# A change to a kernel

A Trainium2 kernel in raw Bass. Each change is traced through the code before it is run; then its result is given, and at the end why.

## The inputs

From the reference program:

~~~python
D_MODEL = 1024
BATCH = 1
SEQ = 256
DEPTH = 1
HEAD_DIM = 64
SWA_HEADS = 8
SWA_KV_HEADS = 2
SWA_WINDOW = 128
SWA_BLOCK = 128
RNN_WIDTH = D_MODEL
RNN_BLOCKS = 16
RNN_BLOCK_WIDTH = RNN_WIDTH // RNN_BLOCKS
RNN_CONV = 4
RGLRU_C = 8.0
MOBA_HEADS = 8
MOBA_BLOCK = 256
MOBA_TOPK = 3
NUM_BUCKETS = 32
MAX_DISTANCE = 2048
D_FF = 2816
FFN_CONV = 3
RMS_EPS = 1e-6
NEG_INF = -1e30
N_BRANCH = 3
SWA_Q = SWA_HEADS * HEAD_DIM
SWA_KV = SWA_KV_HEADS * HEAD_DIM
MOBA_W = MOBA_HEADS * HEAD_DIM
IN_WIDTHS = (SWA_Q, SWA_KV, SWA_KV, RNN_WIDTH, RNN_WIDTH, MOBA_W, MOBA_W, MOBA_W, N_BRANCH * D_MODEL)
IN_OFFSETS = tuple(sum(IN_WIDTHS[:i + 1]) for i in range(len(IN_WIDTHS) - 1))
D_IN = sum(IN_WIDTHS)
D_MIX = SWA_Q + RNN_WIDTH + MOBA_W
DEPTH_2 = 2
CHUNK = 64
MEM_LEN = 256
HEAD_GROUP = 64
A_WIDTH = 384
B_WIDTH = 320
C_WIDTH = 320
MIX_WIDTH = A_WIDTH + B_WIDTH + C_WIDTH
N_MIX_GROUPS = MIX_WIDTH // HEAD_GROUP
C_GROUPS = C_WIDTH // HEAD_GROUP
A_KERNEL = 31
X_HEADS = 4
def setup_inputs(seed=0):
    out = dict(first_inputs(seed))
    for name, value in second_inputs(seed + 1).items():
        if name != "x":
            out[name + "_2"] = value
    return out
def setup_inputs(seed=0):
    import zlib
    import numpy as np
    out = dict(_drawn_inputs(seed))
    spreads = {}
    factors = {'norm_mix': 2.819,
     'qnorm_a': 4.773,
     'knorm_a': 8.0,
     'sinks': 5.302,
     'rnn_conv_b': 4.051,
     'rnn_gate_a_b': 8.0,
     'rnn_gate_x_b': 8.0,
     'qnorm_c': 6.119,
     'knorm_c': 8.0,
     'ffn_conv_b': 4.348,
     'ln_a_g_2': 3.002,
     'ln_a_b_2': 3.082,
     'ln_c_g_2': 3.085,
     'ln_c_b_2': 4.079,
     'norm_x_g_2': 7.356,
     'norm_mem_g_2': 4.947,
     'norm_final_g_2': 8.449,
     'norm_ffn_g_2': 3.677}
    for name, (base, spread) in spreads.items():
        noise = np.random.default_rng([zlib.crc32(name.encode()), seed]).standard_normal(out[name].shape)
        drawn = base * np.exp(spread * noise) if base else spread * noise
        out[name] = __import__('jax').numpy.asarray(drawn.astype(out[name].dtype))
    for name, factor in factors.items():
        out[name] = (out[name] * factor).astype(out[name].dtype)
    return out
~~~

## The kernel

This version passes the check below. Parts that the changes do not touch are left out, as marked.

~~~python
from contextlib import ExitStack
import numpy as np
import concourse.bass as bass
from concourse import mybir
ALU = mybir.AluOpType
ACT = mybir.ActivationFunctionType
F32 = mybir.dt.float32
F32R = mybir.dt.float32r
U32 = mybir.dt.uint32
I32 = mybir.dt.int32
AX_X = mybir.AxisListType.X
P = 128
T = 256
TB = T // P
D = 1024
DC = D // P
HD = 64
NHEAD = 16
# ... lines 19 to 27 left out
SLOT = 2048
RAW = 6
# ... lines 30 to 35 stand in the diff
A_VAL, A_GATE, B_GATE, C_GATE, B_IN, C_U, C_V = 0, 384, 768, 1088, 1408, 1728, 2048
VEC = [("b_mod", 48), ("norm_mix", 8), ("norm_ffn", 8), ("rnn_conv_w", 32), ("rnn_conv_b", 8),
# ... lines 38 to 62 left out
NORM = {"mix": 0, "ffn": 1, "mix0": 2, "x0": 3, "ffn0": 4, "mix1": 5, "x1": 6, "ffn1": 7}
# ... lines 64 to 70 left out
def plan(w):
# ... lines 72 to 86 left out
    def modulator(n=1):
        for _ in range(n):
            j = next(mods)
            dense("mod", w["w_mod"][0], [(j * 256, 256)], None)
    modulator(7)
    for j in range(4):
        dense("xr", w_in, [(XR + j * 256, 256)], "act")
        modulator(j == 0)
# ... lines 95 to 106 left out
    for i in range(12):
        j, b = divmod(i, 3)
        dense("g", w_in, [(GL + b * D + j * 256, 256)], "act")
        modulator(i > 0)
    wb = w["w_branch"][0]
    for j in range(4):
        dense("branch_b", wb, [(j * 256, 256)], "dve", k0=4)
        modulator(j == 0)
        dense("branch_a", wb, [(j * 256, 256)], "dve", kchunks=4)
    for j in range(4):
# ... lines 117 to 127 stand in the diff
            dense(f"mixa{l}", wi, [(A_VAL + t * P, P), (A_GATE + t * P, P)], "dve")
        dense(f"mix_bg{l}", wi, [(B_GATE, 256)], "act")
# ... lines 130 to 152 left out
def build_program(nc, w, onehot, out, bias_dram):
    groups = plan(w)
    first_slot, at = [], 0
    for _, slots, _ in groups:
        first_slot.append(at)
        at += len(slots)
    n_dense = at
    stage_groups = {}
# ... lines 161 to 164 left out
    for g, (_, _, reader) in enumerate(groups):
        if reader:
            count[reader] += 1
            reads_at[g] = count[reader]
# ... lines 169 to 176 stand in the diff
            if reader is None:
                plain_no[n] = len(plain_no)
# ... lines 179 to 198 stand in the diff
            return ctx.enter_context(nc.sbuf_tensor(name, shape, dt))
        sems = {}
        def sem(name):
            if name not in sems:
                sems[name] = ctx.enter_context(nc.semaphore(name))
            return sems[name]
        raw = sb("raw", [P, RAW, SLOT])
# ... lines 206 to 212 left out
        oph = sb("oph", [P, 24, T], F32R)
        opl = sb("opl", [P, 24, T], F32R)
        work = sb("work", [P, DC, T])
        arena = sb("arena", [P, 5888])
# ... lines 217 to 221 left out
        cact = sb("cact", [P, DC])
        rt = sb("rt", [P, T])
        ident = sb("ident", [P, P])
        ones = sb("ones", [P, P])
# ... lines 226 to 230 left out
        pair = ctx.enter_context(nc.psum_tensor("pair", [P, PAIRS, 2, 512], F32))
        misc = ctx.enter_context(nc.psum_tensor("misc", [P, 4, 512], F32))
        banks = pair[:, :, :, :].rearrange("p a b c -> p (a b) c")
# ... lines 234 to 243 left out
        def aview(at, *shape):
            size = int(np.prod(shape))
            v = arena[:, at:at + size]
# ... lines 247 to 253 left out
        oh = arena[0:32, 2048:2048 + T]
        relb = arena[0:32, 2400:2400 + NHEAD]
        brow = arena[0:NHEAD, 2560:2560 + 512]
# ... lines 257 to 262 left out
                 work[:, 2:4, :].rearrange("p a b -> p (a b)")[:, 0:384]]
        pt_buf = [work[:, 4:6, :].rearrange("p a b -> p (a b)")[:, 0:384],
# ... lines 265 to 270 stand in the diff
        xrp = spare[:, 0:DC * (T + 3)].rearrange("p (c t) -> p c t", c=DC)
        gw = spare[:, 2072:3096].rearrange("p (k c d) -> p k c d", k=2, c=DC)
# ... lines 273 to 298 left out
        m_sq = oph[:, 0:8, :].rearrange("p a b -> p (a b)").rearrange("p (i d) -> p i d", i=TB)
        queries, keys_at = [b[:, 0:8, :] for b in (oph, opl)], [b[:, 8:16, :] for b in (oph, opl)]
        values_at = [b[:, 16:24, :].rearrange("p a b -> p (a b)").rearrange("p (i d) -> p i d", i=TB) for b in (oph, opl)]
# ... lines 302 to 308 left out
        ohf, olf = oph[:, :, :].rearrange("p a b -> p (a b)"), opl[:, :, :].rearrange("p a b -> p (a b)")
# ... lines 310 to 316 left out
            return misc[:, (0, 1, 3, 2, 3, 2, 3)[t // 2], (t % 2) * T:(t % 2 + 1) * T]
        def att_bank(i):
# ... lines 319 to 324 stand in the diff
            return 1 if j == 0 else 6 * j - 1
        @block.sync
        def _(sp):
            sp.dma_start(x_tok, w["x"][0].rearrange("(i p) d -> p i d", p=P)).then_inc(sem("x_landed"), 16)
            sp.dma_start(cact[:], w["c"][0].rearrange("(k p) -> p k", p=P),
                         allow_slow_non_contiguous=True).then_inc(sem("c_landed"), 16)
# ... lines 331 to 340 stand in the diff
                            sp.wait_ge(sem("mod_summed"), dve_no[j] + 1)
                    dst = raw[:, raw_of(n), :].rearrange("p (c m) -> p c m", m=256)
                    for src, c0, nc_, col, width, at_ in parts:
                        sp.dma_start(dst[:, c0:c0 + nc_, at_:at_ + width],
                                     src.rearrange("(c p) m -> p c m", p=P)[:, :, col:col + width])\
                          .then_inc(sem(f"landed{raw_of(n)}"), 16)
# ... lines 347 to 356 left out
            def load(E, e, k):
                r = moe_raw(k)
                sp.wait_ge(sem("lo_ready"), E * MOE_SLOTS + (n_split + k - RAW + 1))
                src, width = source(e, k % MOE_SLOTS)
                sp.dma_start(raw[:, r, :].rearrange("p (c m) -> p c m", m=width), src).then_inc(sem(f"landed{r}"), 16)
            def moe_pass(p):
                with sp.Fori(0, NE - 1) as e:
# ... lines 364 to 374 left out
            sp.wait_ge(sem("overflow_known"), 1)
# ... lines 376 to 378 left out
            sp.wait_ge(sem("out_written"), 16 * TB)
        @block.gpsimd
        def _(pool):
# ... lines 382 to 392 left out
            def vector_loads():
                pool.wait_ge(sem("rows_cleared"), 1)
                for name, rows in VEC:
# ... lines 396 to 415 left out
                    elif len(flat.shape) == 2:
# ... lines 417 to 428 left out
                pool.dma_start(sinks[:], bass.AP(w["sinks"].tensor, 0, [[0, P], [1, 8]])).then_inc(sem("table_landed"), 16)
# ... lines 430 to 441 left out
            pool.wait_ge(sem("mod_direct"), 1)
            pool.wait_ge(sem("mod_summed"), 1)
            pool.memset(xrp[:, :, 0:3], 0.0).then_inc(sem("xr_padded"), 1)
            for k, name in enumerate(("rnn_gate_a_w", "rnn_gate_x_w")):
                for half in range(2):
# ... lines 447 to 460 stand in the diff
                pool.memset(prod[:, :, 0:2], 0.0).then_inc(sem("mix_padded"), 1)
                pool.wait_ge(sem("h_lo"), DC * (NORM[f"mix{l}"] + 1))
# ... lines 463 to 469 left out
                for k in range(3):
                    for half in range(2):
# ... lines 472 to 474 left out
                        pool.dma_start(gb[64 * half:64 * half + 64, k, :],
                                       bass.AP(w["gmlp_b_2"].tensor, (l * 5 + g) * P, [[0, 64], [1, P]]))\
# ... lines 477 to 488 left out
        def _(act):
            st = {"hi": 0}
            def ahead(i):
                while st["hi"] <= min(i, n_split - 1):
                    i_, n = st["hi"], slot_of[st["hi"]]
                    st["hi"] += 1
                    act.wait_ge(sem(f"landed{raw_of(n)}"), landed_at[n])
                    if i_ >= SPLIT:
                        act.wait_ge(sem("slot_used"), i_ - SPLIT + 1)
                    size = size_of[n]
                    act.copy(whi[:, i_ % SPLIT, 0:size], raw[:, raw_of(n), 0:size]).then_inc(sem("hi_ready"), 1)
            def ahead_of(g, n=2):
                ahead(split_no[first_slot[g]] + n)
            def group(g):
                last = first_slot[g] + len(groups[g][1]) - 1
                ahead(split_no[last] + 2)
                act.wait_ge(sem("slot_used"), split_no[last] + 1)
                return pair[:, pair_seq[g] % PAIRS, :, 0:T]
            def norm(name, src, after, shift=None):
                k = NORM[name]
                for j in range(4):
                    g = stage_groups[after][j]
                    ahead(split_no[first_slot[g]] + len(groups[g][1]) + 1)
                    act.wait_ge(sem("dve_read"), reads_at[g])
                    act.activation(work[:, 2 * j:2 * j + 2, :], src[:, 2 * j:2 * j + 2, :], ACT.Square).then_inc(sem("sq_ready"), 1)
                act.wait_ge(sem("squares_summed"), SUMS.index(name) + 1)
# ... lines 515 to 518 left out
            def high(name, shift=None):
                k = NORM[name]
                for c in range(DC):
                    act.wait_ge(sem("h_scaled"), DC * k + c + 1)
                    if shift is None:
                        act.copy(hh[:, c], work[:, c]).then_inc(sem("h_hi"), 1)
# ... lines 525 to 528 left out
            act.activation(cact[:], cact[:], ACT.Silu).then_inc(sem("c_ready"), 1)
            for j in range(4):
                act.wait_ge(sem("x_turned"), j + 1)
                act.copy(xT[:, 2 * j:2 * j + 2, :], banks[:, j, :].rearrange("p (c t) -> p c t", c=2)).then_inc(sem("x_copied"), 1)
                act.wait_ge(sem("x_copied"), j + 1)
# ... lines 534 to 540 stand in the diff
            act.activation(rt[:], misc[:, 0, 0:T], ACT.Sqrt, bias=consts[:, 0:1], scale=1.0 / D)\
                .then_inc(sem("root_ready"), 1)
            row_copy(2)
            ahead_of(stage_groups["xr"][0], 0)
            row_copy(3)
            high("mix", shift=0)
            ahead_of(stage_groups["xr"][0], 2)
# ... lines 548 to 552 left out
            def split_group(g):
                ahead_of(g)
                act.wait_ge(sem("slot_used"), split_no[first_slot[g]] + 1)
# ... lines 556 to 563 left out
            for j, g in enumerate(stage_groups["xr"]):
                ps = split_group(g)
                act.copy(xrp[:, 2 * j:2 * j + 2, 3:3 + T], ps).then_inc(sem("act_read"), 1)
            for j, g in enumerate(stage_groups["yr"]):
                ps = split_group(g)
                act.copy(yg[:, 2 * j:2 * j + 2, :], ps).then_inc(sem("act_read"), 1)
# ... lines 570 to 590 left out
            def hidden_out(half):
                act.wait_ge(sem("rnn_ob"), half + 1)
                act.copy(oph[:, 4 + 4 * half:8 + 4 * half, :], work[:, 4 * half:4 * half + 4, :]).then_inc(sem("rnn_ob_hi"), 1)
            tiles = [("qa", qa), ("ka", ka), ("qc", qc), ("kc", kc)]
            act.wait_ge(sem("bands_stored"), 16)
            i = 0
            for stage, dst in tiles:
                for j, g in enumerate(stage_groups[stage]):
# ... lines 599 to 606 left out
                    act.copy(dst[:, 2 * j:2 * j + 2, :], ps).then_inc(sem("act_read"), 1)
# ... lines 608 to 612 left out
            for j, g in enumerate(stage_groups["va"]):
                ps = split_group(g)
                act.copy(va, ps[:, :, 0:P]).then_inc(sem("act_read"), 1)
# ... lines 616 to 618 left out
            def values_out(j):
                ps = split_group(stage_groups["vc"][j])
                act.copy(vc[:, :, j * 256:(j + 1) * 256], ps).then_inc(sem("act_read"), 1)
# ... lines 622 to 630 left out
            def turned(h):
# ... lines 632 to 634 left out
                act.copy(pt_buf[h % 2], misc[:, 2, 0:384]).then_inc(sem("att_pt_sb"), 1)
            def out_high(i):
                act.wait_ge(sem("att_o"), 2 * i + 2)
                chunk = i if i < 4 else 8 + i
                act.copy(oph[:, chunk], att_bank(i)).then_inc(sem("att_out_hi"), 1)
            def gate(i):
                ps = split_group(stage_groups["g"][i])
                act.activation(g_tanh(*divmod(i, 3)), ps, ACT.Tanh, scale=0.5).then_inc(sem("act_read"), 1)
# ... lines 643 to 645 left out
            for h in range(NHEAD):
                if h + 1 < NHEAD:
# ... lines 648 to 653 left out
                ahead_of(beside[h], 2 if h < 12 else 3)
# ... lines 655 to 657 left out
            for j in range(4):
                ahead_of(stage_groups["branch_c"][j])
# ... lines 660 to 665 stand in the diff
                if j < FC:
                    ps = group(ups[j])
# ... lines 668 to 676 left out
                if j >= 2:
                    act.wait_ge(sem("u_ready"), j - 1)
                    act.copy(oph[:, j - 2], uf[:, (j - 2) % 3]).then_inc(sem("u_hi"), 1)
            for l in range(2):
                norm(f"mix{l}", xT, ("down", "down2")[l])
# ... lines 682 to 693 left out
                act.copy(y8[:, 3:5, :], ps).then_inc(sem("act_read"), 1)
                ps = group(stage_groups[f"mix_bgcg{l}"][0])
                act.copy(y8[0:64, 5, :], ps[0:64, 0]).then_inc(sem("mix_bg2"), 1)
                act.copy(cg[:, 2, :], ps[:, 1]).then_inc(sem("act_read"), 1)
                ps = group(stage_groups[f"mix_cg{l}"][0])
                act.copy(cg[:, 0:2, :], ps).then_inc(sem("act_read"), 1)
# ... lines 700 to 712 left out
                def keys(j):
                    ps = group(stage_groups[f"xk{l}"][j])
                    act.copy(keys_at[0][:, 2 * j:2 * j + 2, :], ps).then_inc(sem("kvq_hi"), 1)
                def values(j):
                    ps = group(stage_groups[f"xv{l}"][j])
                    act.copy(values_at[0][:, :, j * 256:(j + 1) * 256], ps).then_inc(sem("kvq_hi"), 1)
# ... lines 719 to 721 left out
                act.wait_ge(sem("squares_summed"), SUMS.index(f"v{l}") + 1)
                act.activation(rt[:], misc[:, 1, 0:T], ACT.Sqrt, bias=consts[:, 0:1], scale=1.0 / 320).then_inc(sem("root_ready"), 1)
                keys(1)
                for i in range(TB):
                    act.wait_ge(sem("v_turned"), 2 * l + i + 1)
                    act.copy(vtok[:, i, :], misc[:, 2 + i, 0:384]).then_inc(sem("spatial_ready"), 1)
                keys(2)
                act.wait_ge(sem("ws_turned"), l + 1)
                act.copy(wst[:, 0:4, :], misc[:, 0, :].rearrange("p (g j) -> p g j", g=4)).then_inc(sem("spatial_ready"), 1)
                act.copy(wst[:, 4, :], misc[:, 1, 0:P]).then_inc(sem("spatial_ready"), 1)
# ... lines 732 to 735 left out
                act.wait_ge(sem("squares_summed"), SUMS.index(f"a{l}") + 1)
# ... lines 737 to 745 left out
                act.wait_ge(sem("squares_summed"), SUMS.index(f"y{l}") + 1)
# ... lines 747 to 749 left out
                for c in range(DC):
                    act.wait_ge(sem("y_scaled"), DC * l + c + 1)
                    act.copy(hh[:, c], work[:, c]).then_inc(sem("y_hi"), 1)
                values(3)
                norm(f"x{l}", xT, f"mixout{l}")
                for j, g in enumerate(stage_groups[f"xq{l}"]):
                    ps = group(g)
                    act.copy(queries[0][:, 2 * j:2 * j + 2, :], ps).then_inc(sem("kvq_hi"), 1)
# ... lines 758 to 766 left out
                def x_out(h):
                    act.wait_ge(sem("x_o"), 4 * l + h + 1)
                    act.copy(hh[:, 2 * h:2 * h + 2, :], x_bank(l, h).rearrange("p (a b) -> p a b", a=2)).then_inc(sem("xo_hi"), 1)
# ... lines 770 to 781 left out
                if l == 0:
                    ups2 = stage_groups["up2"]
                    for j in range(FC + 1):
# ... lines 785 to 789 left out
                        if j >= 1:
                            act.wait_ge(sem("dve_read"), reads_at[ups2[j - 1]])
                            act.copy(oph[:, j - 1], uf[:, (j - 1) % 3]).then_inc(sem("u2_hi"), 1)
            ahead(n_split - 1)
            for q in range(4):
# ... lines 795 to 798 left out
                act.copy(hn_tok[:, q // 2, (q % 2) * 512:(q % 2 + 1) * 512], banks[:, q, :]).then_inc(sem("hn_tok"), 1)
            def moe_hi(E, k):
                r, q = moe_raw(k), (n_split + k) % SPLIT
                act.wait_ge(sem(f"landed{r}"), E * (16 * JE) + (total[r] + 16 * (k // RAW + 1)))
                act.wait_ge(sem("slot_used"), E * MOE_SLOTS + (n_split + k - SPLIT + 1))
                act.copy(whi[:, q, :], raw[:, r, :]).then_inc(sem("hi_ready"), 1)
            def moe_expert(e, u, p):
# ... lines 806 to 811 left out
                def hidden_hi(j):
                    act.wait_ge(sem("m_hT"), E * JE + (j + 1))
                    act.copy(h_hi[j % 2], misc[:, 1 if j == JE - 1 else 0, :]).then_inc(sem("m_hhi"), 1)
                for j in range(JE):
# ... lines 816 to 820 left out
                    if j == 4:
                        act.wait_ge(sem("m_ct"), E + 1)
                        act.copy(comb_t[:, u], misc[:, 1, 0:T]).then_inc(sem("m_c"), 1)
                upto(MOE_SLOTS - 1)
                for half in range(2):
                    act.wait_ge(sem("m_x"), Q * 2 + (3 + half))
                    act.copy(xg_hi[1 - u][:, half * 512:(half + 1) * 512], misc[:, 1 - half, :]).then_inc(sem("m_xhi"), 1)
# ... lines 828 to 830 left out
                act.copy(ye, misc[:, 2:4, :].rearrange("p a b -> p (a b)")).then_inc(sem("m_yc"), 1)
            def moe_pass(p):
                for half in range(2):
                    act.wait_ge(sem("m_x"), 2 * (NE + 1) * p + half + 1)
                    act.copy(xg_hi[0][:, half * 512:(half + 1) * 512], misc[:, 1 - half, :]).then_inc(sem("m_xhi"), 1)
# ... lines 836 to 850 left out
            for i in range(TB):
                for b in range(2):
                    act.wait_ge(sem("fin_pe"), 1 + 2 * i + b + 1)
                    act.copy(hn_tok[:, i, b * 512:(b + 1) * 512], banks[:, 2 * i + b, :]).then_inc(sem("fin_act"), 1)
# ... lines 855 to 858 left out
        def _(pe):
            def three(out_, w_hi, w_lo, x_hi, x_lo, start, stop, weights_move=False):
                for i, (a, b) in enumerate(((w_hi, x_hi), (w_hi, x_lo), (w_lo, x_hi))):
                    lhs, rhs = (b, a) if weights_move else (a, b)
                    ins = pe.matmul(out_, lhs, rhs, start=start and i == 0, stop=stop and i == 2)
                return ins
            def free_pair(g):
                q = pair_seq[g]
# ... lines 867 to 873 stand in the diff
                done = 0
                for k, (_, nch) in enumerate(slots):
                    n = first_slot[g] + k
                    i = split_no[n]
                    pe.wait_ge(sem("lo_ready"), i + 1)
                    halves = [(m, c) for m in range(2) for c in range(nch)]
                    if each_chunk is not None:
                        halves = [(m, c) for c in range(nch) for m in range(2)]
                    for m, c in halves:
                        x = chunk0 + done + c
                        if each_chunk is not None and m == 0:
                            pe.wait_ge(*each_chunk(x))
                        wh, wl = whi[:, i % SPLIT, c * 256:(c + 1) * 256], wlo[:, i % SPLIT, c * 256:(c + 1) * 256]
                        start, stop = done + c == 0, k == len(slots) - 1 and c == nch - 1
                        if weights_move:
                            tok = slice(m * P, (m + 1) * P)
                            ins = three(pair[:, q, m, 0:width], wh[:, 0:width], wl[:, 0:width], xh[:, x, tok],
                                        xl[:, x, tok], start, stop, True)
                        else:
                            col = slice(m * P, (m + 1) * P)
# ... lines 894 to 901 stand in the diff
                    ins = pe.matmul(mod_bank(2 * j + m, 2 * j + m + 1), macc[:, dve_no[j] % 2, m * P:(m + 1) * P], ones[:, 0:1],
                                    start=True, stop=True)
# ... lines 904 to 919 stand in the diff
                pe.wait_ge(sem("sq_ready"), 4 * k + j + 1)
                for c in (2 * j, 2 * j + 1):
                    ins = pe.matmul(misc[:, 0, 0:T], ones[:], squares[:, c], start=(c == 0), stop=(c == DC - 1))
# ... lines 923 to 931 stand in the diff
            def h_chunk(k):
                return lambda c: (sem("h_lo"), DC * k + c + 1)
            pe.wait_ge(sem("consts_ready"), 1)
            pe.wait_ge(sem("x_landed"), 16)
            for j in range(4):
                for c in (2 * j, 2 * j + 1):
                    for i in range(TB):
                        ins = pe.transpose(banks[:, j, (c % 2) * T + i * P:(c % 2) * T + (i + 1) * P],
# ... lines 940 to 942 left out
            mod_product(0)
            mod_product(2)
            mod_columns(1)
            for j in range(4):
                sums(0, j, start_sq)
            mod_columns(3)
            pe.wait_ge(sem("vec0_landed"), 16 * N_VEC0_DMAS)
            pe.transpose(misc[:, 1, 0:P], stage_rows[:, 0, :], ident[:]).then_inc(sem("pe_start"), 1)
            mod_product(5)
            mod_columns(4)
            mod_turned(0)
            mod_turned(2)
            mod_turned(5)
            mod_columns(6)
            mod_product(7)
            mod_turned(7)
# ... lines 959 to 963 left out
            pe.matmul(misc[0:NHEAD, 3, 0:T], relb, oh, start=True, stop=True).then_inc(sem("pe_start"), 1)
# ... lines 965 to 1032 left out
            for h in range(NHEAD):
# ... lines 1034 to 1039 left out
                if h + 2 < NHEAD:
                    scores(h + 2)
                if h < 12:
                    dense_group(beside[h], hh, hl)
                else:
                    pe.wait_ge(sem("rnn_ob_lo"), 2)
                    dense_group(beside[h], oph, opl, chunk0=4)
                    pe.wait_ge(sem("att_out_lo"), 4)
                    dense_group(stage_groups["branch_a"][h - 12], oph, opl)
                pe.wait_ge(sem("att_pt_sb"), h + 1)
                if 1 <= h <= 12:
                    mod_columns(7 + h)
# ... lines 1052 to 1060 left out
                pe.matmul(o[half, P:T], v[:, 1], pt_buf[h % 2][:, T:384], start=False, stop=True).then_inc(sem("att_o"), 1)
            pe.wait_ge(sem("att_out_lo"), 8)
# ... lines 1063 to 1072 stand in the diff
                for stage in ("mixa", "mix_bg", "mix_bgcg", "mix_cg", "mix_bin", "mix_binuv", "mix_u", "mix_v"):
                    for g in stage_groups[f"{stage}{l}"]:
                        dense_group(g, hh, hl, each_chunk=h_chunk(k0) if first else None)
# ... lines 1076 to 1084 left out
                def keys(j):
                    dense_group(stage_groups[f"xk{l}"][j], oph, opl)
                def values(j):
                    dense_group(stage_groups[f"xv{l}"][j], oph, opl, weights_move=True)
                pe.wait_ge(sem("mem_lo"), DC * (l + 1))
                pe.wait_ge(sem("act_read"), reads_at[stage_groups[f"mix_v{l}"][0]])
                def over_v(src, bank, name):
                    pe.matmul(misc[:, bank, 0:T], ones[64:128, :], src[64:128, 0], start=True, stop=False)
                    pe.matmul(misc[:, bank, 0:T], ones[:], src[:, 1], start=False, stop=False)
                    pe.matmul(misc[:, bank, 0:T], ones[:], src[:, 2], start=False, stop=True).then_inc(sem(name), 1)
# ... lines 1095 to 1143 left out
                into_norm(f"mixout{l}", f"x{l}", hh, hl, each_chunk=lambda c: (sem("y_lo"), DC * l + c + 1))
# ... lines 1145 to 1180 left out
                into_norm(f"xo{l}", f"ffn{l}", hh, hl, each_chunk=lambda c: (sem("xo_lo"), 4 * l + c // 2 + 1))
                if l == 0:
                    for i, g in enumerate(stage_groups["up2"]):
                        dense_group(g, hh, hl, each_chunk=h_chunk(NORM["ffn0"]) if i == 0 else None)
                    into_norm("down2", "mix1", oph, opl, each_chunk=lambda c: (sem("u2_lo"), c + 1))
# ... lines 1186 to 1204 left out
            pe.matmul(misc[:, 0, 16:16 + NE], ones[:], sel[:, 1], start=False, stop=True).then_inc(sem("ranked"), 1)
# ... lines 1206 to 1223 left out
            def moe_expert(e, u, p):
                E, Q = e + NE * p, e + (NE + 1) * p
                def gate_or_up(j, kind):
                    for half in range(2):
                        k = (0 if j == 0 else 6 * j - 2) + 2 * kind + half
                        q = (n_split + k) % SPLIT
                        pe.wait_ge(sem("lo_ready"), E * MOE_SLOTS + (n_split + k + 1))
# ... lines 1231 to 1244 left out
                def down(j):
# ... lines 1246 to 1248 left out
                    for half in range(2):
                        k = (6 * j + 8 if j < JE - 1 else 6 * j + 4) + half
                        q = (n_split + k) % SPLIT
                        pe.wait_ge(sem("lo_ready"), E * MOE_SLOTS + (n_split + k + 1))
# ... lines 1253 to 1311 left out
        def _(dve):
# ... lines 1313 to 1317 left out
            def ahead(i):
                while st["lo"] <= min(i, n_split - 1):
                    i_, n = st["lo"], slot_of[st["lo"]]
                    st["lo"] += 1
                    dve.wait_ge(sem("hi_ready"), i_ + 1)
                    size = size_of[n]
                    dve.tensor_tensor(wlo[:, i_ % SPLIT, 0:size], raw[:, raw_of(n), 0:size],
                                      whi[:, i_ % SPLIT, 0:size].bitcast(F32), ALU.subtract).then_inc(sem("lo_ready"), 1)
            def ahead_of(g, n=2):
                ahead(split_no[first_slot[g]] + n)
            def group(g):
                last = first_slot[g] + len(groups[g][1]) - 1
                ahead(split_no[last] + 2)
                dve.wait_ge(sem("slot_used"), split_no[last] + 1)
# ... lines 1332 to 1336 left out
            def norm(name, src, gains, shift=None):
                k = NORM[name]
                if name != "mix":
                    dve.wait_ge(sem("root_ready"), ROOTS.index(name) + 1)
# ... lines 1341 to 1344 left out
                def lowered(c):
                    dve.wait_ge(sem("h_hi"), DC * k + c + 1)
                    if shift is None:
# ... lines 1348 to 1351 left out
                for c in range(DC):
                    scaled(c)
                    if c >= 1 and name != "ffn1":
# ... lines 1355 to 1367 stand in the diff
                    else:
                        ins = dve.scalar_tensor_tensor(macc[:, i % 2], row, cact[:, c:c + 1], macc[:, i % 2], ALU.mult, ALU.add)
                    if c < DC - 1:
                        link(ins)
                    else:
                        ins.then_inc(sem("mod_summed"), 1)
# ... lines 1374 to 1380 left out
            link(dve.memset(brow, NEG))
            dve.wait_ge(sem("c_ready"), 1)
            mod_slot(1)
            mod_slot(3)
            mod_slot(4)
# ... lines 1386 to 1389 left out
            mod_slot(6)
            ahead_of(stage_groups["xr"][0], 0)
            bm = VROW["b_mod"]
            def modulation(j0, j1):
                dve.wait_ge(sem("mod_columns"), j1)
                a, b = 2 * j0, 2 * j1
                link(dve.tensor_tensor(mod[:, a:b], vec[:, bm + a:bm + b], mod_bank(a, b), ALU.add))
# ... lines 1397 to 1412 left out
            dve.memset(brow[0:8, 0:WIN], NEG).then_inc(sem("brow_ready"), 2)
# ... lines 1414 to 1471 left out
            def rnn_low(half):
                q = slice(4 * half, 4 * half + 4)
                dve.wait_ge(sem("rnn_ob_hi"), half + 1)
                low(opl[:, 4 + 4 * half:8 + 4 * half, :], work[:, q, :], oph[:, 4 + 4 * half:8 + 4 * half, :], "rnn_ob_lo")
            for i, g in enumerate(stage_groups["qa"] + stage_groups["ka"] + stage_groups["qc"] + stage_groups["kc"]):
                ahead_of(g)
# ... lines 1478 to 1483 left out
            ahead_of(stage_groups["va"][0])
            rnn_low(1)
            ahead_of(stage_groups["vc"][0], 0)
            dve.wait_ge(sem("root_ready"), ROOTS.index("qk") + 1)
# ... lines 1488 to 1493 left out
                    dve.scalar_tensor_tensor(qk[:, t], qk[:, t], col(names[t], 0), spread_bank(t), ALU.mult, ALU.mult)\
                        .then_inc(sem("qk_normed"), 1)
# ... lines 1496 to 1502 stand in the diff
                dve.tensor_tensor_reduce(s_buf[b][:, 0:P], misc[:, b, 0:P], bias_buf[b][:, P:T], 1.0, floor, ALU.add, ALU.max,
                                         s[:, 0:1]).then_inc(sem("att_max"), 1)
                dve.tensor_tensor_reduce(s_buf[b][:, P:384], misc[:, b, P:384], bias_buf[b], 1.0, floor, ALU.add, ALU.max,
# ... lines 1506 to 1516 left out
            def out_low(i):
                chunk = i if i < 4 else 8 + i
                dve.wait_ge(sem("att_out_hi"), i + 1)
                low(opl[:, chunk], att_bank(i), oph[:, chunk], "att_out_lo")
            def gated_branch(j, k):
                g = stage_groups[("branch_a", "branch_b", "branch_c")[k]][j]
                dve.wait_ge(sem("slot_used"), split_no[first_slot[g]] + 1)
# ... lines 1524 to 1556 left out
            for j, g in enumerate(stage_groups["branch_c"]):
# ... lines 1558 to 1563 left out
                dve.tensor_tensor(mrg[:, j % 2], mrg[:, j % 2], g_tanh(j, 0), ALU.add).then_inc(sem("merged_f"), 1)
                dve.wait_ge(sem("merged_hi"), j + 1)
                dve.scalar_tensor_tensor(opl[:, 16 + 2 * j:18 + 2 * j, :], mrg[:, j % 2], 0.5,
                                         oph[:, 16 + 2 * j:18 + 2 * j, :].bitcast(F32), ALU.mult, ALU.subtract).then_inc(sem("merged_lo"), 1)
# ... lines 1568 to 1573 left out
            for j in range(FC + 2):
                if j < FC:
                    ps = group(ups[j])
                    dve.wait_ge(sem("up_tap2"), 2 * (j + 1))
                    for k, back in ((1, 1), (0, 2)):
                        for m in range(2):
# ... lines 1580 to 1585 left out
                            elif m == 1:
# ... lines 1587 to 1592 left out
                        dve.wait_ge(sem("u_hi"), i - 2)
                    dve.tensor_tensor(uf[:, i % 3], sg[:, i % 3], acc[:, i % 3, 1], ALU.mult).then_inc(sem("u_ready"), 1)
# ... lines 1595 to 1608 stand in the diff
            def add_plain(g, j):
                ps = group(g)
                dve.tensor_tensor(xT[:, 2 * j:2 * j + 2, :], ps, xT[:, 2 * j:2 * j + 2, :], ALU.add).then_inc(sem("dve_read"), 1)
            for l in range(2):
# ... lines 1613 to 1641 left out
                for c in range(DC):
                    dve.wait_ge(sem("mem_hi"), DC * l + c // 2 * 2 + 2)
                    dve.scalar_tensor_tensor(opl[:, c], misc[:, c // 2, (c % 2) * T:(c % 2 + 1) * T], vec[:, mg + c:mg + c + 1],
                                             oph[:, c].bitcast(F32), ALU.mult, ALU.subtract).then_inc(sem("mem_lo"), 1)
# ... lines 1646 to 1669 left out
                dve.wait_ge(sem("root_ready"), ROOTS.index(f"v{l}") + 1)
# ... lines 1671 to 1705 left out
                dve.wait_ge(sem("root_ready"), ROOTS.index(f"a{l}") + 1)
# ... lines 1707 to 1711 left out
                dve.wait_ge(sem("root_ready"), ROOTS.index(f"y{l}") + 1)
# ... lines 1713 to 1805 left out
            def moe_lo(E, k):
                r, q = moe_raw(k), (n_split + k) % SPLIT
                dve.wait_ge(sem("hi_ready"), E * MOE_SLOTS + (n_split + k + 1))
                dve.tensor_tensor(wlo[:, q, :], raw[:, r, :], whi[:, q, :].bitcast(F32), ALU.subtract).then_inc(sem("lo_ready"), 1)
# ... lines 1810 to 1907 left out
~~~

## The check

Each version is built for the chip and then run in the instruction-level simulator with its race detector on. The run must end, and the outputs must be finite and agree with the reference within bounds. A version can fail by a data race, a semaphore race, a deadlock, NaN or inf, wrong values, a read of memory that it has not written, or a refusal by the build. The simulator fills memory that was never written with NaN and refuses most reads of bytes that still belong to an earlier tile. The race detector takes semaphore waits and drains, with what follows from them, as order. Queue order serves between TensorE's matmuls and transposes, except in the row-tile case below; on another engine it does not order a compute instruction's write after an earlier compute instruction's read, whatever the distance. It also counts as data races, when nothing orders them, two engines on one PSUM bank and 32-partition quadrant, reads included; two matmuls from different row tiles of one tiling mode into one bank and quadrant; and two Pool instructions in which different Q7 cores both read or both write the same 16 partitions, the cores being counted from each operand's start partition. A wait on an engine's compute instruction covers its earlier compute instructions. Most reads of SBUF or PSUM bytes last written under another tensor's name are refused, padding included.

## Change 1, to the kernel above

~~~diff
--- before.py
+++ after.py
@@ -30,6 +30,10 @@
 RING = 4
 SPLIT = 3
 BAND = 384
+BAND_ROWS = 32
+LATE_MODS = (20, 21)
+SPARE_MODS = (22, 23)
+SPARE_DONE = (12, 20)
 PAIRS = 2
 MOE_SLOTS = 6 * JE
 QA, KA, VA, XR, YR, QC, KC, VC, GL = 0, 512, 640, 768, 1792, 2816, 3328, 3840, 4352
@@ -117,11 +121,12 @@
         dense("branch_c", wb, [(j * 256, 256)], "dve", kchunks=4, k0=12)
     for j in range(4):
         dense("w_out", w["w_out"][0], [(j * 256, 256)], "dve")
+    modulator(2)
     for j in range(FC):
         dense("up", w["w_up"][0], [(j * P, P), (FF + j * P, P)], "dve")
+        modulator(2 if j == 0 else 0)
     for j in range(4):
         dense("down", w["w_down"][0], [(j * 256, 256)], "dve", FC)
-        modulator(2 if j < 2 else 0)
     for l in range(2):
         wi = w["w_in_2"][l]
         for t in range(3):
@@ -169,8 +174,10 @@
             pair_seq[g] = len(order)
             order.append(g)
     landed_at, total, size_of, plain_no, split_no, slot_of = {}, [0] * RAW, {}, {}, {}, []
+    raw_at, freed_by, last_in = {}, {}, {}
+    ring_no = 0
     def raw_of(n):
-        return RING + n if n < RAW - RING else (n - (RAW - RING)) % RING
+        return raw_at[n]
     n = 0
     for stage, slots, reader in groups:
         for parts, _ in slots:
@@ -179,20 +186,29 @@
             else:
                 split_no[n] = len(split_no)
                 slot_of.append(n)
+            if n < RAW - RING:
+                raw_at[n] = RING + n
+            elif plain_no.get(n) in SPARE_MODS:
+                raw_at[n] = RING + SPARE_MODS.index(plain_no[n])
+            else:
+                raw_at[n] = ring_no % RING
+                ring_no += 1
+            freed_by[n] = last_in.get(raw_at[n])
+            last_in[raw_at[n]] = n
             total[raw_of(n)] += 16 * len(parts)
             landed_at[n] = total[raw_of(n)]
             size_of[n] = 256 * max(p[1] + p[2] for p in parts)
             n += 1
     n_split = len(split_no)
-    bands = nc.dram_tensor("bias_bands", (NHEAD, P, BAND), F32).ap()
+    bands = nc.dram_tensor("bias_bands", (NHEAD, BAND_ROWS, BAND), F32).ap()
     mod_slots = [first_slot[g] for g in stage_groups["mod"]]
-    mod_on_pe = (0, 2, 5, 7)
+    mod_on_pe = (0, 2, 5, 7, *LATE_MODS)
     pe_no = {j: i for i, j in enumerate(mod_on_pe)}
     dve_mods = [j for j in range(24) if j not in mod_on_pe]
     dve_no = {j: i for i, j in enumerate(dve_mods)}
     column_no = {j: i for i, j in enumerate([1, 3, 4, 0, 2, 5, 6, 7, *range(8, 24)])}
     def moe_raw(k):
-        return RING + k % RAW if k % RAW < RAW - RING else raw_of(n_dense + k % RAW - (RAW - RING))
+        return RING + k % RAW if k % RAW < RAW - RING else (ring_no + k % RAW - (RAW - RING)) % RING
     ctx = ExitStack()
     with ctx:
         def sb(name, shape, dt=F32):
@@ -265,6 +281,7 @@
                   aview(4864, 384)]
         bias_buf = [work[:, 6, :], work[:, 7, :]]
         rows_of_mod = arena[0:1, 1024:2048].rearrange("p (i t) -> p i t", i=4)
+        late_rows = arena[0:1, 3072:3584].rearrange("p (i t) -> p i t", i=2)
         spare = raw[:, RING:RAW, :].rearrange("p a b -> p (a b)")
         tail_hi, tail_lo = opf[:, 0, 16 * T:], opf[:, 1, 16 * T:]
         macc = tail_lo[:, 1536:2048].rearrange("p (a t) -> p a t", a=2)
@@ -319,6 +336,8 @@
             return misc[:, 3, 0:T]
         def mod_bank(a, b):
             return misc[:, 2, 384 + a:384 + b]
+        def mod_row(i):
+            return (banks[0:1, i, 0:T], rows_of_mod[:, i, :]) if i < 4 else (misc[0:1, 1, (i - 4) * T:(i - 3) * T], late_rows[:, i - 4, :])
         def x_bank(l, h):
             return pair[:, 1 - pair_seq[stage_groups[f"xo{l}"][0]] % PAIRS, h % 2, :]
         def gate_last(j):
@@ -331,10 +350,12 @@
             n = 0
             for _, slots, _ in groups:
                 for parts, _ in slots:
-                    if n >= RAW:
-                        j = plain_no.get(n - RING)
+                    if plain_no.get(n) in SPARE_MODS:
+                        sp.wait_ge(sem("merged_f"), 4)
+                    elif freed_by[n] is not None:
+                        j = plain_no.get(freed_by[n])
                         if j is None:
-                            sp.wait_ge(sem("lo_ready"), split_no[n - RING] + 1)
+                            sp.wait_ge(sem("lo_ready"), split_no[freed_by[n]] + 1)
                         elif j in pe_no:
                             sp.wait_ge(sem("mod_direct"), pe_no[j] + 1)
                         else:
@@ -447,14 +468,16 @@
                     src = w[name][0].rearrange("(t h) c d -> h c t d", h=2)
                     pool.dma_start(gw[64 * half:64 * half + 64, k], src[half]).then_inc(sem("gate_w_landed"), 16)
             pool.wait_ge(sem("brow_ready"), 2)
-            pool.dma_start(bands, brow[:, 0:BAND].unsqueeze(1).to_broadcast([NHEAD, P, BAND])).then_inc(sem("bands_stored"), 16)
+            pool.dma_start(bands, brow[:, 0:BAND].unsqueeze(1).to_broadcast([NHEAD, BAND_ROWS, BAND])).then_inc(sem("bands_stored"), 16)
             pool.wait_ge(sem("bands_stored"), 16)
             pool.wait_ge(sem("rnn_ob_lo"), 2)
             for h in range(NHEAD):
                 if h >= 2:
                     pool.wait_ge(sem("att_max"), 2 * (h - 1))
-                pool.dma_start(bias_buf[h % 2], bass.AP(bands.tensor, h * P * BAND + P - 1, [[BAND - 1, P], [1, T]]))\
-                    .then_inc(sem(f"bias_landed{h % 2}"), 16)
+                for r in range(0, P, BAND_ROWS):
+                    pool.dma_start(bias_buf[h % 2][r:r + BAND_ROWS],
+                                   bass.AP(bands.tensor, h * BAND_ROWS * BAND + P - 1 - r, [[BAND - 1, BAND_ROWS], [1, T]]))\
+                        .then_inc(sem(f"bias_landed{h % 2}"), 16)
             for l in range(2):
                 pool.wait_ge(sem("dve_read"), reads_at[stage_groups[("down", "down2")[l]][-1]])
                 link(pool.memset(yap[:, :, 0:30], 0.0))
@@ -534,7 +557,7 @@
                 act.activation(start_sq[:, 2 * j:2 * j + 2, :], xT[:, 2 * j:2 * j + 2, :], ACT.Square).then_inc(sem("sq_ready"), 1)
             def row_copy(i):
                 act.wait_ge(sem("mod_direct"), i + 1)
-                act.copy(rows_of_mod[:, i, :], banks[0:1, i, 0:T]).then_inc(sem("mod_row"), 1)
+                act.copy(mod_row(i)[1], mod_row(i)[0]).then_inc(sem("mod_row"), 1)
             row_copy(0)
             row_copy(1)
             act.wait_ge(sem("squares_summed"), 1)
@@ -660,6 +683,8 @@
                 act.wait_ge(sem("merged_f"), j + 1)
                 act.activation(oph[:, 16 + 2 * j:18 + 2 * j, :], mrg[:, j % 2], ACT.Copy, scale=0.5).then_inc(sem("merged_hi"), 1)
             norm("ffn", xT, "w_out", shift=24)
+            for j in LATE_MODS:
+                row_copy(pe_no[j])
             ups = stage_groups["up"]
             fw, fb = VROW["ffn_conv_w"], VROW["ffn_conv_b"]
             for j in range(FC + 2):
@@ -867,7 +892,7 @@
                 if q >= PAIRS:
                     before = order[q - PAIRS]
                     pe.wait_ge(sem(f"{groups[before][2]}_read"), reads_at[before])
-            def dense_group(g, xh, xl, weights_move=False, width=256, chunk0=0, each_chunk=None, columns=None):
+            def dense_group(g, xh, xl, weights_move=False, width=256, chunk0=0, each_chunk=None):
                 free_pair(g)
                 q = pair_seq[g] % PAIRS
                 slots = groups[g][1]
@@ -894,8 +919,6 @@
                             ins = three(pair[:, q, m, 0:T], wh[:, col], wl[:, col], xh[:, x], xl[:, x], start, stop)
                     ins.then_inc(sem("slot_used"), 1)
                     done += nch
-                    if columns and k in columns:
-                        mod_columns(columns[k])
             def mod_columns(j):
                 pe.wait_ge(sem("mod_summed"), dve_no[j] + 1)
                 for m in range(2):
@@ -904,16 +927,17 @@
                 ins.then_inc(sem("mod_columns"), 1)
             def mod_product(j):
                 n, i = mod_slots[j], pe_no[j]
-                pe.wait_ge(sem("x_copied"), i + 1)
+                if i < 4:
+                    pe.wait_ge(sem("x_copied"), i + 1)
                 pe.wait_ge(sem(f"landed{raw_of(n)}"), landed_at[n])
                 for c in range(DC):
-                    ins = pe.matmul(banks[0:1, i, 0:T], cact[:, c:c + 1], raw[:, raw_of(n), c * 256:(c + 1) * 256],
+                    ins = pe.matmul(mod_row(i)[0], cact[:, c:c + 1], raw[:, raw_of(n), c * 256:(c + 1) * 256],
                                     start=(c == 0), stop=(c == DC - 1))
                 ins.then_inc(sem("mod_direct"), 1)
             def mod_turned(j):
                 pe.wait_ge(sem("mod_row"), pe_no[j] + 1)
                 for m in range(2):
-                    ins = pe.matmul(mod_bank(2 * j + m, 2 * j + m + 1), rows_of_mod[:, pe_no[j], m * P:(m + 1) * P], ones[0:1, 0:1],
+                    ins = pe.matmul(mod_bank(2 * j + m, 2 * j + m + 1), mod_row(pe_no[j])[1][:, m * P:(m + 1) * P], ones[0:1, 0:1],
                                     start=True, stop=True)
                 ins.then_inc(sem("mod_columns"), 1)
             def sums(k, j, squares=work):
@@ -923,9 +947,9 @@
                 if j == 3:
                     ins.then_inc(sem("squares_summed"), 1)
             def into_norm(stage, name, xh, xl, **how):
-                each, columns = how.pop("each_chunk", None), how.pop("columns", {})
+                each = how.pop("each_chunk", None)
                 for j, g in enumerate(stage_groups[stage]):
-                    dense_group(g, xh, xl, each_chunk=each if j == 0 else None, columns=columns.get(j), **how)
+                    dense_group(g, xh, xl, each_chunk=each if j == 0 else None, **how)
                     if j >= 1:
                         sums(NORM[name], j - 1)
                 sums(NORM[name], 3)
@@ -1063,10 +1087,16 @@
             for g in stage_groups["branch_c"]:
                 dense_group(g, oph, opl, chunk0=12)
             into_norm("w_out", "ffn", oph, opl, chunk0=16, each_chunk=lambda x: (sem("merged_lo"), (x - 16) // 2 + 1))
+            for j in LATE_MODS:
+                mod_product(j)
             for i, g in enumerate(stage_groups["up"]):
                 dense_group(g, hh, hl, each_chunk=h_chunk(1) if i == 0 else None)
-            into_norm("down", "mix0", oph, opl, each_chunk=lambda c: (sem("u_lo"), c + 1),
-                      columns={0: {1: 20, 2: 21}, 1: {0: 22, 1: 23}})
+                if i == 0:
+                    for j in LATE_MODS:
+                        mod_turned(j)
+                if i in SPARE_DONE:
+                    mod_columns(SPARE_MODS[SPARE_DONE.index(i)])
+            into_norm("down", "mix0", oph, opl, each_chunk=lambda c: (sem("u_lo"), c + 1))
             for l in range(2):
                 k0 = NORM[f"mix{l}"]
                 first = True
@@ -1355,13 +1385,14 @@
                         lowered(c - 1)
                 if name != "ffn1":
                     lowered(DC - 1)
-            def mod_slot(j):
+            def mod_slot(j, chunks=range(DC)):
                 n = mod_slots[j]
-                dve.wait_ge(sem(f"landed{raw_of(n)}"), landed_at[n])
                 i = dve_no[j]
-                if i >= 2:
-                    dve.wait_ge(sem("mod_columns"), column_no[dve_mods[i - 2]] + 1)
-                for c in range(DC):
+                if 0 in chunks:
+                    dve.wait_ge(sem(f"landed{raw_of(n)}"), landed_at[n])
+                    if i >= 2:
+                        dve.wait_ge(sem("mod_columns"), column_no[dve_mods[i - 2]] + 1)
+                for c in chunks:
                     row = raw[:, raw_of(n), c * 256:(c + 1) * 256]
                     if c == 0:
                         ins = dve.tensor_scalar(macc[:, i % 2], row, cact[:, 0:1], None, ALU.mult)
@@ -1496,7 +1527,7 @@
             def peak(h):
                 b, s = h % 2, small[:, h % 2]
                 dve.wait_ge(sem("att_scores"), h + 1)
-                dve.wait_ge(sem(f"bias_landed{h % 2}"), 16 * (h // 2 + 1))
+                dve.wait_ge(sem(f"bias_landed{h % 2}"), 16 * (P // BAND_ROWS) * (h // 2 + 1))
                 if h >= 2:
                     dve.wait_ge(sem("att_pt"), h - 1)
                 floor = sinks[:, h:h + 1] if h < 8 else NEG
@@ -1595,14 +1626,10 @@
                 if j >= 2:
                     dve.wait_ge(sem("u_hi"), j - 1)
                     low(opl[:, j - 2], uf[:, (j - 2) % 3], oph[:, j - 2], "u_lo")
-            down = split_no[first_slot[stage_groups["down"][0]]]
-            ahead(down + 2)
-            mod_slot(20)
-            mod_slot(21)
-            ahead(down + 3)
-            mod_slot(22)
-            ahead(down + 4)
-            mod_slot(23)
+                if 4 <= j < 4 + 2 * DC:
+                    k, c = divmod(j - 4, DC)
+                    mod_slot(SPARE_MODS[k], (c,))
+            ahead_of(stage_groups["down"][0])
             modulation(20, 24)
             for j, g in enumerate(stage_groups["down"]):
                 add_modulated(g, j, 40)
~~~

### Trace

1. Hunks in order.
- Constants: `BAND_ROWS = 32`, `LATE_MODS = (20, 21)`, `SPARE_MODS = (22, 23)`, `SPARE_DONE = (12, 20)`.
- `plan`: modulators 20, 21 follow `w_out`; 22, 23 follow `up` 0; those after `down` 0 and 1 go.
- Raw slots: `raw_at`, `freed_by`, `ring_no`; 22 and 23 land in raw 4 and 5; `moe_raw` uses `ring_no`.
- `bands` is 32 rows per head; `mod_on_pe` gains 20 and 21.
- `late_rows` is `arena[0:1, 3072:3584]`; `mod_row(i)` for i = 4, 5 is in `misc` bank 1.
- SP: wait by `freed_by`, or on `merged_f` 4.
- Pool: narrower band store, four bias DMAs per head on `bias_landed0/1`.
- ACT: `row_copy` through `mod_row`; two late copies after `norm("ffn")`.
- PE: `columns` argument removed; `mod_product` with `x_copied` only for i < 4; late products, turns, and columns 22, 23 in the `up` loop.
- DVE: `mod_slot` by chunks, bias wait times 4, one chunk per `up` trip, the four slots before `down` removed.

2. Bands. Old row q of head h was `brow[h, 127 - q + t]`. New source for q = r + p: offset `P - 1 - r` + 383p, which is row p, column 127 - r - p + t. First, r = 0, p = 0: columns 127 to 382. Last, r = 96, p = 31: columns 0 to 255. All lie in 384 columns, and each row stays in 0 to 31. Values are the same.

3. Can `bias_landed` waits be met by a wrong increment? Head h waits `16 * 4 * (h // 2 + 1)`: 64 for h = 0, 256 for h = 6, 512 for h = 15. Four DMAs give 64 each. Head h's DMAs are issued only after `att_max` >= 2(h - 1), so `peak(h - 2)` has passed its wait and finished both reads. Full counts mean all four landed. Closed.

4. Raw ring. n = 0, 1 take raw 4, 5; n = 2 to 5 take 0 to 3 with `freed_by` None; n = 6 takes raw 0, freed by 2, as `n - RING` did. Plain numbers before the moved ones: 7, then 1, 11 and 1 make 20, agreeing with four formerly placed after `down`. At the seam, with `w_out` 0..3 at ring r+1, r+2, r+3, r: m20 takes r+1, m21 r+2, `up` 0 r+3, `up` 1 r, `up` 2 r+1 (freed by m20), `up` 3 r+2 (freed by m21). `moe_raw` continues from `ring_no`, and `total` counts 22 and 23 in raw 4 and 5, which `moe_hi` adds in. Consistent.

5. Does the seam deadlock? ACT's norm reaches `ahead(w_out3 + 2)`, that is `up` 1, whose space needs only `w_out` 3's `lo_ready`. `up` 2 needs `mod_direct` >= 5, and PE reaches `mod_product(20)` right after the `w_out` sums. SP's `merged_f` >= 4 wait stands after the `w_out` and `up` 0 loads, so those loads do not hang on it. No cycle in the printed lines.

6. Spare slots 4 and 5. `spare` holds `xrp` and `gw`; its other views, if any, are in left-out lines, as is the home of `mrg`. Whether `merged_f` 4 covers every user cannot be settled. Nothing is claimed here.

7. DVE chunks. `dve_mods` is 1, 3, 4, 6, 8..19, 22, 23. For 22, i = 16, waiting on the column of 18 (`mod_columns` 19); for 23, i = 17, waiting on 19's. Mod 22 runs at j = 4..11, 23 at j = 12..19. PE asks for `mod_summed` 17 after `up` 12, and 18 after `up` 20; DVE needs only groups up to 11 and 19 for those. `macc` lies in `opl` chunks 22 and 23; the up loop's `low` reaches chunk 21, and `w_out`'s reads of 22 and 23 are finished by then. No wait cycle and no overwrite.

8. Column counts. `mod_turned(20)` and `(21)` give 21 and 22, then 22 and 23 give 23 and 24. `modulation(20, 24)` waits for 24. PE reads rows by `mod_row` >= 5 and 6, which ACT supplies before `group(ups[0])`. The order of increments agrees with `column_no`.

9. The late products in PSUM. `mod_row(4)[0]` is `misc[0:1, 1, 0:256]`; `mod_row(5)[0]` is `misc[0:1, 1, 256:512]`. A bank holds 512 fp32 values, so both are bank 1, quadrant 0. The earlier four were at `banks[0:1, i, 0:T]`, a separate bank each. PE issues:
`for j in LATE_MODS: mod_product(j)`
Product 20 raises `mod_direct` to 5. Product 21 then waits only for `landed{raw_of(n)}`; the `x_copied` wait is skipped for i >= 4, and nothing waits for `mod_row`. Its eight matmuls write bank 1.
ACT issues `row_copy(4)`: `act.wait_ge(sem("mod_direct"), i + 1)`, which is 5, then reads `misc[0:1, 1, 0:256]`.
So the ACT read and product 21's writes may coincide: two engines, one bank, one quadrant. The PSUM page of the Trainium skill says different columns of a bank and quadrant still collide, and that guarding must be by bank and quadrant, not by address.

10. Can another wait order them? For the read to come after product 21, ACT must have seen something PE or SP raised after it. Before `row_copy(4)`, ACT's `norm` waits on `dve_read` for `w_out`, on `squares_summed` (raised before product 20), and on `h_scaled` from DVE, which hangs on `root_ready` from ACT. An extra weight fetch in a left-out part of the norm could reach `up` 2 at most, giving `mod_direct` 5; `up` 3 is freed by m21, but splitting it needs `slot_used` of `up` 0, whose matmuls need the h being made in that same norm. For the reverse order, product 21 must follow ACT's copy; it waits on its DMA only, and m21's load is gated on `w_out` 1's `lo_ready`. Neither direction is ordered. ACT's long `high` loop makes real overlap unlikely in time, but time is not a wait.

11. Remaining points. Product 20 against ACT's square root touches bank 1 and, as the start square root shows, bank 0. `row_copy(5)` waits for 6, after the last write. `mod_turned` writes bank 2. `late_rows` in the arena beside the `up` buffers depends on left-out views. Operands of the new matmuls have the same form as the four old ones; the ACT copy from PSUM to SBUF in fp32 is legal.

12. Weighing. Bands, ring, chunked modulators and column counts hold. The unordered pair on `misc` bank 1, quadrant 0 between ACT's `row_copy(4)` and PE's `mod_product(21)` exists on every schedule as a missing order. Its data would likely be right, so no wrong value should precede it. The forecast is a data race report; the doubt left is whether the detector flags unordered bank sharing when the accesses are apart in time.

Verdict before the run: it fails with a data race (chance of passing: 13 in 100).

### Result

The version failed with a data race.

~~~text
PsumBankConflict: PSUM bank conflict (core 0): Activation READ(misc) and the earlier PE WRITE(misc) both use PSUM bank 5, partitions 0-31, and nothing orders them: the earlier instruction is PE instruction #2330 and engine Activation is only synchronized with PE instructions through #2322.
Prior Instruction I-6987 :  PE Matmult out=[dt.float32@misc_set+768:[[2048, 1], [1, 256]]] in=[dt.float32@raw_set+3840:[[12288, 128], [1, 256]], dt.float32@cact_set+7:[[8, 128], [1, 1]]] start_tensor_calc=False stop_tensor_calc=True tile_size=(128, 32) tile_position=(0, 0)  update:S[mod_direct]++1
Current Instruction I-1973 : ACT TensorCopy wait:S[mod_direct]>=5 out=[dt.float32@arena_set+3072:[[5888, 1], [1, 256]]] in=[dt.float32@misc_set+512:[[2048, 1], [1, 256]]]  update:S[mod_row]++1
~~~

## Trying a fix

Step 9 found this: PE #2330, writing `misc_set+768`, is `mod_product(21)`'s last matmul; ACT's wait for 5 covers only #2322, product 20. The repair can order bank 1; delaying both copies until `mod_direct` is 6 does so without parking PE before the `up` groups.

~~~diff
--- before.py
+++ after.py
@@ -684,4 +684,5 @@
                 act.activation(oph[:, 16 + 2 * j:18 + 2 * j, :], mrg[:, j % 2], ACT.Copy, scale=0.5).then_inc(sem("merged_hi"), 1)
             norm("ffn", xT, "w_out", shift=24)
+            act.wait_ge(sem("mod_direct"), len(mod_on_pe))
             for j in LATE_MODS:
                 row_copy(pe_no[j])
~~~

`len(mod_on_pe)` is 6, so both copies follow product 21's last write. PE needs nothing from ACT's copies before raising it, and m21's load needs only an earlier `lo_ready`, so no cycle arises. The copies' own waits for 5 and 6 then pass. What remains is what the stopped run may have hidden: `late_rows` against the `up` buffers in the arena, and users of raw 4 and 5 after `merged_f` 4. Chance of passing: 73 in 100.

The patched version passed the check.

The run confirms that the wait for `mod_direct` 6 orders both late copies after both products, and the check finds neither a cycle nor a second fault; it was not run on a chip. The patch cures the fault. It gives up copying row 4 before product 21 ends, which one shared bank and quadrant allow only if the copy is ordered before product 21 starts. A wait by PE on `mod_row` 5 before product 21 would order the pair in the other direction.

## Why change 1 failed

The rule that decides the case is in the PSUM page of the Trainium skill: two engines on one bank and 32-partition quadrant need an order, whichever columns they touch. Before the change, products 0, 2, 5 and 7 were safe because `banks[0:1, i, 0:T]` gives each its own bank.

On a chip an overlap would raise PSUM_COLLISION and could corrupt the copied row, by the same page; whether the two overlap in time was not run.

The trace in hindsight. Step 9 decided it, and step 10 tried both directions of order and found none.

The recounts in steps 2, 3, 4 and 7 hold: band columns 0 to 382, bias waits 64, 256 and 512, 20 modulators before the moved ones, and `macc` in chunks 22 and 23.

Steps 6 and 11 left the other users of `spare` and of the arena open, and step 10 allowed for a left-out part of the norm. The result settles step 12's doubt: the detector does flag disjoint columns of one bank by missing order. The pass of the patched version shows that the checker finds no fault in those left-out areas.

To carry over. When products that each had a PSUM bank are moved into halves of one bank, on the same quadrant, check whether the engine that copies out the first half is ordered against the matmuls that fill the second; a wait for the first product's count does not cover them.
